# A change to a kernel

A Trainium2 kernel in raw Bass. Each change is traced through the code before it is run; then its result is given, and at the end why.

## The inputs

From the reference program:

~~~python
D_MODEL = 1024
BATCH = 1
SEQ = 512
DEPTH = 2
N_EVEN = (DEPTH + 1) // 2
N_ODD = DEPTH // 2
M_WIDTH = D_MODEL // 2
M_HEADS = 4
M_HEAD_DIM = M_WIDTH // M_HEADS
M_CONV = 4
QKV_BLOCK = 4
M_CHUNK = 64
S_WIDTH = D_MODEL // 2
S_GROUP = 16
S_GROUPS = S_WIDTH // S_GROUP
S_STATE = 64
DT_MIN = 1e-3
DT_MAX = 1e-1
IN_EVEN = 2 * M_WIDTH + S_WIDTH
MIX_EVEN = M_WIDTH + S_WIDTH
H_EXPAND = 128
H_HEADS = D_MODEL // H_EXPAND
H_WIDTH = H_HEADS * H_EXPAND
H_CHUNK = 64
IN_ODD = 4 * H_WIDTH
D_FF = -(-8 * D_MODEL // (3 * 256)) * 256
EPS = 1e-6
GRID_W = 64
CHUNK = 128
Q_BLOCK = 128
N_HEADS = 8
N_KV_HEADS = 2
HEAD_DIM = 64
GQA_GROUP = N_HEADS // N_KV_HEADS
ATTN_WIDTH = N_HEADS * HEAD_DIM
KV_WIDTH = N_KV_HEADS * HEAD_DIM
SG_HEADS = 8
SG_HEAD_DIM = 64
SG_WIDTH = SG_HEADS * SG_HEAD_DIM
MIX_WIDTH = ATTN_WIDTH + SG_WIDTH
IN_WIDTH = ATTN_WIDTH + 2 * KV_WIDTH + 2 * SG_WIDTH
D_FF_2 = 2816
CONV_W = 3
ROPE_THETA = 10000.0
_drawn_inputs = setup_inputs
def setup_inputs(seed=0):
    out = dict(first_inputs(seed))
    for name, value in second_inputs(seed + 1).items():
        if name != "x":
            out[name + "_2"] = value
    return out
def setup_inputs(seed=0):
    import zlib
    import numpy as np
    out = dict(_drawn_inputs(seed))
    spreads = {}
    factors = {'ab_conv_b': 3.871,
     'ab_a_re': 8.0,
     'ab_b_glu': 8.0,
     'c_lb_raw': 7.497,
     'q_norm_g_2': 7.096,
     'k_norm_g_2': 7.112,
     'sg_norm_g_2': 6.507,
     'sg_b_2': 3.343,
     'conv_b_2': 5.971}
    for name, (base, spread) in spreads.items():
        noise = np.random.default_rng([zlib.crc32(name.encode()), seed]).standard_normal(out[name].shape)
        drawn = base * np.exp(spread * noise) if base else spread * noise
        out[name] = __import__('jax').numpy.asarray(drawn.astype(out[name].dtype))
    for name, factor in factors.items():
        out[name] = (out[name] * factor).astype(out[name].dtype)
    return out
~~~

## The kernel

This version passes the check below. Parts that the changes do not touch are left out, as marked.

~~~python
from contextlib import ExitStack, contextmanager
import numpy as np
import concourse.bass as bass
from concourse import mybir
F32 = mybir.dt.float32
F32R = mybir.dt.float32r
ALU = mybir.AluOpType
ACT = mybir.ActivationFunctionType
AX = mybir.AxisListType
P = 128
SEQ = 512
D = 1024
KD = D // P
TT = SEQ // P
D_FF = 2816
KF = D_FF // P
# ... lines 17 to 28 left out
RING = 4
AHEAD = 4
GROUP = 3
SLAB_K = 8
DOWN = [8, 8, KF - 16]
# ... lines 34 to 50 left out
def plan_rows():
    at = 0
    for name, count in (("norm", 64), ("attn_norm", 16), ("ffn_norm", 16), ("conv_w", 16), ("conv_b", 4),
# ... lines 54 to 56 left out
                        ("sg_norm", 8), ("pad", 8), ("up_conv", 2 * 4 * 2 * KF)):
# ... lines 58 to 102 left out
        before = dict(self.seen)
# ... lines 104 to 112 left out
def program(nc, a):
    ctx = ExitStack()
    with ctx:
# ... lines 116 to 133 left out
        hid_hi = place("hid_hi", [P, KF, SEQ], F32R)
        hid_lo = place("hid_lo", [P, KF, SEQ], F32R)
# ... lines 136 to 138 left out
        shifted, ident, ones = lead[:, 0:2 * P], lead[:, P:2 * P], lead[:, 2 * P:3 * P]
# ... lines 140 to 158 left out
        lb = place("lb", [P, 8, 8])
        def m(name, shape, kb, dt=F32):
            assert M0 + 1024 * kb + 4 * int(np.prod(shape[1:])) <= M1, name
            return place(name, shape, dt, at=M0 + int(1024 * kb))
        def hm(name, shape, kb):
            assert H0 + 1024 * kb + 4 * int(np.prod(shape[1:])) <= M0, name
# ... lines 165 to 171 stand in the diff
        sq_mix = m("sq_mix", [P, KD, SEQ], 0)
        y_ffn = hm("y_ffn", [P, KD, SEQ], 0)
        sq_ffn = hm("sq_ffn", [P, KD, SEQ], 16)
        xm = m("xm", [P, 4, SEQ], 0)
        zs = m("zs", [P, 4, SEQ], 8)
        us = m("us", [P, 4, STEP, CH], 16)
# ... lines 178 to 197 left out
        s5_state = hm("s5_state", [P, GROUPS, CH], 8)
        s5_w = hm("s5_w", [P, GROUPS, CH], 16)
        s5_z = hm("s5_z", [P, GROUPS, CH], 24)
        ys_step = hm("ys_step", [P, GROUPS, CH], 16)
        ys = m("ys", [P, 4, SEQ], 64)
        gate = hm("gate", [P, 4, SEQ], 8)
# ... lines 204 to 251 left out
        prob_t = [m("prob_t0", [P, TT, SEQ], 64), m("prob_t1", [P, TT, SEQ], 26),
                  hm("prob_t2", [P, TT, SEQ], 0), hm("prob_t3", [P, TT, SEQ], 16)]
# ... lines 254 to 275 left out
        bank = [ctx.enter_context(nc.psum_tensor(f"bank{b}", [P, 512], F32)) for b in range(8)]
        us_dram = nc.dram_tensor("us_dram", [4 * P, STEP, CH], F32, kind="Internal").ap()
        ys_dram = nc.dram_tensor("ys_dram", [4 * P, STEP, CH], F32, kind="Internal").ap()
        bank_free = [sem(f"bank{b}_free") for b in range(8)]
# ... lines 280 to 286 left out
        x_turned, x_ready = sem("x_turned"), sem("x_ready")
# ... lines 288 to 291 left out
        h_scaled, h_high, h_ready, hid_ready = (sem(k) for k in ("h_scaled", "h_high", "h_ready", "hid_ready"))
# ... lines 293 to 296 left out
        def signals(name):
            return {k: sem(f"{name}_{k}") for k in ("pe_to_vector", "pe_to_scalar", "vector_to_pe",
# ... lines 299 to 317 left out
        out_turned, out_ready, out_copied, out_stored = (sem(f"out_{k}") for k in ("turned", "ready", "copied", "stored"))
        def cols(w):
            return w.rearrange("(k p) n -> p k n", p=P)
        SIZE = {"ab_in": 12, "ab_glu": 4, "ab_out": 8, "ffn1": 44, "ffn2": 24, "c_in": 32, "c_out": 8,
                "s_in": 14, "s_out": 8, "up": 44, "down": 24}
        parts = [["ab_in", "ab_glu", "ab_out"], ["ffn1", "ffn2"], ["c_in", "c_out"], ["ffn1", "ffn2"],
                 ["s_in", "s_out"], ["up", "down"], ["s_in", "s_out"], ["up", "down"]]
# ... lines 325 to 327 left out
        N_SLABS = sum(SIZE[s] for part in parts for s in part)
# ... lines 329 to 348 left out
        def _(sp):
            n = Count()
            sp.dma_start(lead[:], a["lead"]).then_inc(lead_in, 16)
            x_rows = a["x"][0].rearrange("(t p) d -> p t d", p=P)
            for half, landed in ((slice(0, D // 2), x_in), (slice(D // 2, D), x_in_rest)):
                sp.dma_start(x_tok[:, :, half], x_rows[:, :, half]).then_inc(landed, 16)
            slab = [0]
            def load(src):
                s = slab[0] % RING
                if slab[0] >= RING:
                    sp.wait_ge(lo_done, n(lo_done))
                sp.dma_start(w_raw[:, s, 0:src.shape[1]], src).then_inc(raw_full[s], 16)
                slab[0] += 1
            def stream(times, slabs, turn):
                if times > 1:
                    with n.loop(sp, times, [(lo_done, slabs)]) as i:
                        turn(i)
                    slab[0] += (times - 1) * slabs
# ... lines 367 to 374 left out
            def pairs(w, v, at):
# ... lines 376 to 380 left out
                stream(KF // 2, RING, turn)
            def deep(w):
                w = cols(w)
                def turn(i):
                    for t in range(RING):
                        for k, c in ((0, 8), (8, 8), (16, KF - 16)):
                            load(w[:, k:k + c, bass.ds(i * (RING * P) + t * P, P)])
                stream(2, RING * len(DOWN), turn)
            def first_rows():
                load_rows(sp, rows_in_fast, a["ab_conv_w"][0].rearrange("t (k p) -> (t k) p", p=P), ROWS["conv_w"])
                for i in range(2):
                    first = ROWS["up_conv"] + i * 4 * 2 * KF
                    load_rows(sp, rows_in_fast, a["conv_w_2"][i].rearrange("t (k p) -> (t k) p", p=P), first)
                    load_rows(sp, rows_in_fast, a["conv_b_2"][i].rearrange("(k p) -> k p", p=P), first + 3 * 2 * KF)
                load_rows(sp, rows_in_fast, a["sg_norm_g_2"].rearrange("l h d -> l (h d)").rearrange("l (k p) -> (l k) p", p=P),
                          ROWS["sg_norm"])
                for key, name in (("q_norm_g_2", "q_norm"), ("k_norm_g_2", "k_norm")):
                    load_twice(sp, rows_in_fast, a[key], ROWS[name])
                for key, name in (("ab_a_re", "a_re"), ("ab_a_im", "a_im")):
                    load_twice(sp, rows_in_fast, a[key][0], ROWS[name])
            def s5_parameters():
# ... lines 402 to 404 left out
                for v, (first, second) in enumerate(((b_re, b_im), (b_im, b_re))):
                    sp.dma_start(s5_b[0:STATE, v], first).then_inc(s5_in_sem, 16)
                    sp.dma_start(s5_b[STATE:P, v], second).then_inc(s5_in_sem, 16)
                for v, (first, second) in enumerate(((c_re, c_im), (c_im, c_re))):
                    sp.dma_start(s5_crow[:, v, :, 0:STATE], first).then_inc(s5_in_sem, 16)
                    sp.dma_start(s5_crow[:, v, :, STATE:P], second).then_inc(s5_in_sem, 16)
                sp.dma_start(s5_ldt[:], a["ab_log_dt"][0].partition_broadcast(P)).then_inc(s5_in_sem, 16)
# ... lines 412 to 422 left out
            def c():
                w = cols(a["c_w_in"][0])
                def turn(h):
                    for v in (0, 1, 3, 2):
                        load(w[:, :, bass.ds(h * P + v * D, P)])
# ... lines 428 to 435 left out
                    load(w[:, :, t * P:(t + 1) * P])
                plain(a["w_o_2"][i], 8)
            def conv_ffn(i):
                pairs(a["w_up_2"][i], a["w_up_2"][i], D_FF)
                deep(a["w_down_2"][i])
            for part in [ab, lambda: ffn(0), c, lambda: ffn(1), lambda: gated(0), lambda: conv_ffn(0),
# ... lines 442 to 452 stand in the diff
            load_rows(pool, gains_in, a["norm_g"].rearrange("l j (k p) -> (l j k) p", p=P), ROWS["norm"])
            def add_squares(sq, ring=KD):
                n(sq_ready, 1)
                for k in range(1, KD - 1):
                    pool.wait_ge(sq_ready, n(sq_ready))
                    if k > 1:
# ... lines 459 to 462 left out
            def add_parts(ready, parts, total, summed, squared=None):
                for j, part in enumerate(parts):
                    pool.wait_ge(ready, n(ready))
                    square = total if j == 0 else part_sq
                    ins = nc.gpsimd.tensor_tensor(square[:], part, part, ALU.mult)
# ... lines 468 to 470 left out
                    if j:
                        pool.wait_ge(done, n.now(done))
                        last = nc.gpsimd.tensor_tensor(total[:], total[:], part_sq[:], ALU.add)
                        if j == len(parts) - 1:
                            last.then_inc(summed, 1)
                        else:
                            last.then_inc(pool_part, 1)
# ... lines 478 to 510 left out
            for i in range(2):
                if i:
                    add_squares(tmp, 4)
                pool.wait_ge(x_ready, 8 * (5 + 2 * i))
# ... lines 515 to 523 left out
        def _(pe):
            n = Count()
            at = {"slab": 0, "bank": 0}
            def take(b):
                pe.wait_ge(bank_free[b], n(bank_free[b]))
                return bank[b]
            def product(hi, lo, slabs, tiles, last=None, halfway=None):
                for _ in range(tiles):
                    out = take(at["bank"] % RING)
                    kt = 0
                    for many in slabs:
                        s = at["slab"] % RING
                        pe.wait_ge(lo_done, n(lo_done))
                        for k in range(many):
                            if last and kt == sum(slabs) - 1:
                                pe.wait_ge(*last)
                            if halfway and kt == KD // 2:
                                halfway()
                            for w, v in ((w_hi, hi), (w_lo, hi), (w_hi, lo)):
                                mm = nc.tensor.matmul(out[:], w[:, s, k], v[:, kt],
                                                      start=(kt == 0 and w is w_hi and v is hi),
                                                      stop=(kt == sum(slabs) - 1 and v is lo))
                            kt += 1
                        mm.then_inc(slab_done, 1)
                        at["slab"] += 1
                    at["bank"] += 1
            def products(hi, lo, slabs, tiles, last=None):
                times = tiles // RING
                per = [(lo_done, RING * len(slabs))] + [(bank_free[b], 1) for b in range(RING)]
                if times == 1:
                    product(hi, lo, slabs, RING, last)
                    return
                with n.loop(pe, times, per):
                    product(hi, lo, slabs, RING, last)
                at["slab"] += (times - 1) * RING * len(slabs)
                at["bank"] += (times - 1) * RING
            def open_group(hi, lo, highs=None):
                outs = [take((at["bank"] + t) % RING) for t in range(GROUP)]
                slots = [(at["slab"] + t) % RING for t in range(GROUP)]
                at["slab"] += GROUP
                at["bank"] += GROUP
                def part(k, first, last):
                    pe.wait_ge(highs or h_ready, n(highs or h_ready))
                    for out, s in zip(outs, slots):
# ... lines 568 to 573 left out
                    for out, s in zip(outs, slots):
                        mm = nc.tensor.matmul(out[:], w_hi[:, s, k], lo[:, k], start=False, stop=last)
# ... lines 576 to 622 left out
            nc.tensor.transpose(take(7)[:, 0:GAINS], rows[0:GAINS, 0], ident[0:GAINS, 0:GAINS]).then_inc(gains_turned, 1)
            def turn_rows():
                for landed in (rows_in, rows_in_fast):
                    pe.wait_ge(landed, 16 * row_dmas[landed])
                for b in range(ROW_BLOCKS):
                    out = take(4 + b % 4)
                    r = block_rows(b)
                    nc.tensor.transpose(out[:, 0:r], rows[0:r, b], ident[0:r, 0:r]).then_inc(par_turned, 1)
# ... lines 631 to 785 left out
            def down():
                pe.wait_ge(hid_ready, n(hid_ready, KF - 1))
                products(hid_hi, hid_lo, DOWN, 8, (hid_ready, n(hid_ready)))
# ... lines 789 to 845 left out
            def gated(i):
# ... lines 847 to 893 left out
                product(h_hi, h_lo, [KD], 2)
# ... lines 895 to 920 left out
                def values(j, t, keys):
# ... lines 922 to 925 left out
                    q = slice(t * P, (t + 1) * P)
# ... lines 927 to 933 left out
                def spread_share(j):
                    out = take(5)
                    pe.wait_ge(share_ready, n(share_ready))
                    for t in range(TT):
                        for hh in range(2):
                            c = 8 * (j % 2) + TT * hh + t
                            mm = nc.tensor.matmul(out[HEAD * hh:HEAD * hh + HEAD, t * P:(t + 1) * P],
                                                  share[:, c:c + 1].to_broadcast([P, HEAD]), ident, start=True, stop=True)
# ... lines 942 to 946 left out
                product(h_hi, h_lo, [KD], 1)
                for u in range(UNITS):
                    out = take(6 + u % 2)
                    pe.wait_ge(exp_ready, n(exp_ready))
                    for s in range(TT):
                        mm = nc.tensor.transpose(out[:, s * P:(s + 1) * P], prob[:, u % 4, s * P:(s + 1) * P], ident)
# ... lines 953 to 967 left out
            def merge():
                first = at["bank"]
                def half(out, s, k0, k, hi, lo):
# ... lines 971 to 974 left out
                slots = [(at["slab"] + t) % RING for t in range(GROUP)]
                outs = [take((first + t) % RING) for t in range(GROUP)]
                sides = [take(4 + t) for t in range(GROUP)]
                for k in range(4):
                    pe.wait_ge(ua_split, n(ua_split))
                    for side, s in zip(sides, slots):
                        if k == 0:
                            pe.wait_ge(lo_done, n(lo_done))
                        half(side, s, 4, k, ua_hi, ua_lo)
# ... lines 984 to 991 left out
                for k in range(4):
                    pe.wait_ge(oa_split, n(oa_split))
                    for out, s in zip(outs, slots):
                        mm = half(out, s, 0, k, oa_hi, oa_lo)
                        if k == 3:
                            mm.then_inc(slab_done, 1)
                    if k == 1:
                        spreads = take(7), take((first + GROUP) % RING)
                        pe.wait_ge(inv_ready, n(inv_ready))
                        for v, out in enumerate(spreads):
                            for t in range(TT):
                                mm = nc.tensor.transpose(out[:, t * P:(t + 1) * P],
                                                         part_inv[:, TT * v + t:TT * v + t + 1].to_broadcast([P, P]), ident)
                        mm.then_inc(scale_ready, 1)
                for m_ in range(GROUP, KD):
                    s = (at["slab"] + m_) % RING
                    out = take((first + m_) % RING)
                    pe.wait_ge(lo_done, n(lo_done))
                    for k in range(4):
                        half(out, s, 0, k, oa_hi, oa_lo)
                    side = take(4 + m_ % GROUP)
                    for k in range(4):
                        mm = half(side, s, 4, k, ua_hi, ua_lo)
# ... lines 1015 to 1034 stand in the diff
            at = {"split": 0, "bank": 0}
            def split():
                if at["split"] < N_SLABS:
                    s = at["split"] % RING
                    act.wait_ge(raw_full[s], n(raw_full[s], 16))
                    nc.scalar.activation(w_hi[:, s], w_raw[:, s], ACT.Copy).then_inc(hi_done, 1)
                    at["split"] += 1
            def slab():
                act.wait_ge(slab_done, n(slab_done))
                split()
            def turns(times, slabs, body, extra=()):
                dry = at["split"] + times * slabs > N_SLABS
                k = times - dry
                if k > 1:
                    per = [(slab_done, slabs)] + [(raw_full[s], 16 * slabs // RING) for s in range(RING)] + list(extra)
                    with n.loop(act, k, per) as i:
                        body(i)
                    at["split"] += (k - 1) * slabs
                elif k:
                    body(0)
                if dry:
                    body(times - 1)
# ... lines 1057 to 1066 left out
            def deviation():
                act.wait_ge(stat_ready, n(stat_ready))
                n(pool_step, KD - 3)
                nc.scalar.activation(dev[:], bank[4][:, 0:TT], ACT.Sqrt, bias=eps[:, 0:1], scale=1.0 / D)\
                    .then_inc(std_ready, 1)
            def leave(y, sq, slabs, gain):
                first = at["bank"]
                load_root()
                def body(i):
                    for t in range(RING):
                        for _ in range(slabs - 1):
                            slab()
# ... lines 1079 to 1083 left out
                        nc.scalar.activation(y[:, k], bank[b][:].unsqueeze(1), ACT.Copy, scale=col_at("norm", i * RING + (gain + t)))\
                            .then_inc(bank_free[b], 1)
                turns(2, RING * slabs, body)
                at["bank"] += KD
                deviation()
            def project():
# ... lines 1090 to 1097 left out
                for t in range(4):
                    slab()
                    b = turned_bank()
                    nc.scalar.activation(xm[:, t], bank[b][:], ACT.Copy).then_inc(bank_free[b], 1)
                for t in range(4):
                    slab()
                for i in range(GROUPS // 4):
                    act.wait_ge(prep["pe_to_scalar"], n(prep["pe_to_scalar"]))
                    nc.scalar.activation(s5_in[:, 4 * i:4 * i + 4], bank[4 + i % 4][:].rearrange("p (g w) -> p g w", g=4),
                                         ACT.Copy).then_inc(bank_free[4 + i % 4], 1)
                act.wait_ge(prep["pe_to_scalar"], n(prep["pe_to_scalar"]))
                nc.scalar.activation(s5_k, bank[4][:].rearrange("p (g w) -> p g w", g=GROUPS), ACT.Copy)\
                    .then_inc(prep["scalar_to_pe"], 1)
                act.drain().then_inc(bank_free[4], 1)
                act.drain().then_inc(prep["scalar_to_vector"], 1)
                act.wait_ge(prep["vector_to_scalar"], n(prep["vector_to_scalar"]))
                for t in range(4):
                    b = turned_bank()
                    nc.scalar.activation(us[:, t], bank[b][:].rearrange("p (c i) -> p i c", i=STEP), ACT.Copy)\
                        .then_inc(bank_free[b], 1)
                act.drain().then_inc(us_ready, 1)
                def gate_in(t):
                    slab()
# ... lines 1121 to 1124 left out
                for j in range(STEP):
                    act.wait_ge(prep["pe_to_scalar"], n(prep["pe_to_scalar"]))
                    nc.scalar.activation(s5_conv[:, :, j], bank[5 + j % 3][:].rearrange("p (g w) -> p g w", g=GROUPS),
                                         ACT.Copy).then_inc(bank_free[5 + j % 3], 1)
# ... lines 1129 to 1136 left out
            def s5_core():
                for i in range(4):
                    act.wait_ge(s5["pe_to_scalar"], n(s5["pe_to_scalar"]))
                    nc.scalar.activation(s5_state[:, 8 * i:8 * i + 8], bank[4 + i][:].rearrange("p (g c) -> p g c", g=8),
                                         ACT.Copy).then_inc(s5["scalar_to_pe"], 1)
                for i in range(4):
                    act.wait_ge(s5["pe_to_scalar"], n(s5["pe_to_scalar"]))
                    nc.scalar.activation(ys_step[:, 8 * i:8 * i + 8], bank[i][:].rearrange("p (g c) -> p g c", g=8),
                                         ACT.Copy).then_inc(bank_free[i], 1)
                act.drain().then_inc(ys_ready, 1)
# ... lines 1147 to 1149 left out
            def s5_glu():
                for t in range(4):
                    slab()
                    nc.scalar.activation(gate[:, t], bank[turned_bank()][:], ACT.Sigmoid, bias=col("b_glu", t))\
                        .then_inc(s5["scalar_to_vector"], 1)
            def lstm_projections():
                for k in range(4):
                    for v, (dst, scale) in enumerate(((qm, 1.0), (km, float(P) ** -0.5), (vf, 1.0), (vt, 1.0))):
                        act.wait_ge(lstm["pe_to_scalar"], n(lstm["pe_to_scalar"]))
                        to = dst[:, k] if v < 3 else dst[:, k].rearrange("p t w -> p (t w)")
                        nc.scalar.activation(to, bank[4 + v][:], ACT.Copy, scale=scale).then_inc(bank_free[4 + v], 1)
                act.drain().then_inc(lstm["scalar_to_pe"], 1)
# ... lines 1162 to 1172 left out
            def lstm_heads():
                act.wait_ge(lstm["vector_to_scalar"], n(lstm["vector_to_scalar"]))
                nc.scalar.activation(rowv[:, 5], rowv[:, 4], ACT.Exp, scale=-1.0).then_inc(lstm["scalar_to_pe"], 1)
                def weights(h):
                    act.wait_ge(top_out, n(top_out))
                    nc.scalar.activation(neg_top[:], bank[4][:], ACT.Copy).then_inc(top_in, 1)
# ... lines 1179 to 1182 left out
                for h in range(M_HEADS):
                    act.wait_ge(lstm["pe_to_scalar"], n(lstm["pe_to_scalar"]))
                    nc.scalar.activation(num_sq[:], bank[3][:], ACT.Square).then_inc(lstm["scalar_to_pe"], 1)
                    nc.scalar.activation(lstm_v[:, h % 2], bank[3][:], ACT.Copy, scale=col("mh_gain", h)).then_inc(bank_free[3], 1)
# ... lines 1187 to 1206 left out
            def high_of_scaled():
                for k in range(KD):
                    act.wait_ge(h_scaled, n(h_scaled))
                    nc.scalar.activation(h_hi[:, k], tmp[:, k % 4], ACT.Copy).then_inc(h_high, 1)
            def enter(gain):
                for k in range(KD):
                    act.wait_ge(x_ready, n(x_ready))
                    nc.scalar.activation(h_hi[:, k], x[:, k], ACT.Copy, scale=col(gain[0], gain[1] + k)).then_inc(h_high, 1)
# ... lines 1215 to 1227 left out
            def c():
# ... lines 1229 to 1236 left out
                def turn(gemm, mixer):
                    if gemm:
                        sigmoid(0)
                    if mixer:
                        act.wait_ge(hgrn["pe_to_scalar"], n(hgrn["pe_to_scalar"]))
                        nc.scalar.activation(c_it[:].rearrange("p t w -> p (t w)"), bank[4][:], ACT.Copy).then_inc(bank_free[4], 1)
                        act.wait_ge(hgrn["pe_to_scalar"], n(hgrn["pe_to_scalar"]))
                        nc.scalar.activation(c_kt[:].rearrange("p t w -> p (t w)"), bank[7][:], ACT.Copy).then_inc(bank_free[7], 1)
                        act.drain().then_inc(hgrn["scalar_to_pe"], 1)
# ... lines 1246 to 1251 left out
                    if gemm:
# ... lines 1253 to 1258 left out
                        slab()
# ... lines 1260 to 1273 left out
            def gated(i):
                if i == 0:
                    enter(("attn_norm", 0))
                for t in IN_ORDER:
# ... lines 1278 to 1284 left out
                    slab()
                    b = turned_bank()
                    act.wait_ge(bank_scaled, n(bank_scaled))
                    if t < 5:
                        nc.scalar.activation(qk_sq[:, t], bank[b][:], ACT.Square).then_inc(qk_squared, 1)
                        nc.scalar.activation(qa[:, t], bank[b][:], ACT.Copy, scale=col("q_norm" if t < 4 else "k_norm", i))\
                            .then_inc(bank_free[b], 1)
                        if t == 3:
                            act.drain().then_inc(qk_in, 1)
                    elif t == 5:
                        nc.scalar.activation(va[:], bank[b][:], ACT.Copy).then_inc(bank_free[b], 1)
                        act.drain().then_inc(v_in, 1)
# ... lines 1297 to 1299 left out
                    for j in {11: (0, 1), 12: (2,), 13: (3,)}.get(t, ()):
                        act.wait_ge(q_roped, n(q_roped))
                        for hh in range(2):
                            r = slice(HEAD * hh, HEAD * hh + HEAD)
                            nc.scalar.activation(q_parts[r, 2 * j + hh], qa[r, j], ACT.Copy).then_inc(q_high, 1)
                    if t == 13:
                        act.drain().then_inc(vv_in, 1)
                        act.wait_ge(v_turned, n(v_turned))
                        nc.scalar.activation(v_tok[:].rearrange("p t w -> p (t w)"), bank[5][:], ACT.Copy).then_inc(bank_free[5], 1)
                        act.drain().then_inc(v_copied, 1)
                        for v in range(2):
                            act.wait_ge(sgw_turned, n(sgw_turned))
                            nc.scalar.activation(sgw_t[:, 4 * v:4 * v + 4].rearrange("p h w -> p (h w)"), bank[6 + v][:],
                                                 ACT.Copy).then_inc(bank_free[6 + v], 1)
                        act.drain().then_inc(sgw_copied, 1)
                    if t == 6:
                        for v in range(TT):
                            act.wait_ge(vv_turned, n(vv_turned))
                            nc.scalar.activation(prob_t[0][:, v], bank[4 + v][:], ACT.Square)
                            nc.scalar.activation(vv_tok[:, v], bank[4 + v][:], ACT.Copy).then_inc(bank_free[4 + v], 1)
                        act.drain().then_inc(vv_copied, 1)
# ... lines 1321 to 1323 left out
                def exps(u):
# ... lines 1325 to 1332 left out
                    if u >= UNITS - LOOK:
                        act.drain().then_inc(bank_free[b], 1)
                def gated_high(j):
                    act.wait_ge(gated_ready, n(gated_ready))
                    nc.scalar.activation(ua_hi[:, j], ua[:, j], ACT.Copy, scale=col("sg_gain", 4 * i + j)).then_inc(ua_high, 1)
                def head_high(j):
                    act.wait_ge(oa_ready, n(oa_ready))
                    nc.scalar.activation(oa_hi[:, j], oa[:], ACT.Copy, scale=col("attn_gain", 4 * i + j)).then_inc(oa_high, 1)
                exps(0)
                slab()
                exps(1)
                for u in range(UNITS):
# ... lines 1345 to 1350 left out
                    if u not in BY_VECTOR:
                        act.wait_ge(prob_turned, UNITS * i + u + 1)
                        nc.scalar.activation(prob_t[h % 4][:, :, t * P:(t + 1) * P],
                                             bank[6 + u % 2][:].rearrange("p (s w) -> p s w", s=TT),
                                             ACT.Copy).then_inc(bank_free[6 + u % 2], 1)
                        act.drain().then_inc(copied_by_scalar, 1)
# ... lines 1357 to 1366 left out
            def stay(slabs, gain, sq, ring=KD):
                if slabs > 1:
                    load_root()
                for k in range(KD):
                    for _ in range(slabs - 1):
                        slab()
                    slab()
                    act.wait_ge(x_ready, n(x_ready))
                    nc.scalar.activation(h_hi[:, k], x[:, k], ACT.Copy, scale=col(gain[0], gain[1] + k)).then_inc(h_high, 1)
                    if k >= ring:
                        act.wait_ge(pool_step, n.now(pool_step) + max(1, k - ring))
# ... lines 1378 to 1383 stand in the diff
                def body(j):
                    for p in range(2):
                        for v in range(2):
                            slab()
                            act.wait_ge(bank_scaled, n(bank_scaled))
                            k = j * 2 + (p + v * KF + base)
                            nc.scalar.activation(tmp[:, 2 * p + v], bank[(first + 2 * p + v) % RING][:], ACT.Identity,
                                                 scale=col_at("up_conv", k + 2 * KF), bias=col_at("up_conv", k + 6 * KF))\
                                .then_inc(act_for_dve, 1)
                        act.wait_ge(dve_for_act, n(dve_for_act))
                        nc.scalar.activation(tmp[:, 2 * p], tmp[:, 2 * p], ACT.Silu).then_inc(act_for_dve, 1)
                turns(KF // 2, RING, body, [(dve_for_act, 2), (bank_scaled, RING)])
                at["bank"] += 2 * KF
# ... lines 1397 to 1406 stand in the diff
            load_root()
            for _ in range(AHEAD):
                split()
# ... lines 1410 to 1420 stand in the diff
            at = {"split": 0, "bank": 0}
            def split():
                if at["split"] < N_SLABS:
                    s = at["split"] % RING
                    dve.wait_ge(hi_done, n(hi_done))
                    nc.vector.tensor_tensor(w_lo[:, s], w_raw[:, s], w_hi[:, s].bitcast(F32), ALU.subtract).then_inc(lo_done, 1)
                    at["split"] += 1
            def turns(times, slabs, body, extra=()):
                dry = at["split"] + times * slabs > N_SLABS
                k = times - dry
                if k > 1:
                    with n.loop(dve, k, [(slab_done, slabs), (hi_done, slabs)] + list(extra)) as i:
                        body(i)
                    at["split"] += (k - 1) * slabs
                elif k:
                    body(0)
                if dry:
                    body(times - 1)
# ... lines 1439 to 1443 left out
            def own(ins, s):
                ins.then_inc(s, 1)
                n(s)
            def flag(s):
                dve.drain().then_inc(s, 1)
# ... lines 1449 to 1462 left out
            def parts_of_h(srcs, k0):
# ... lines 1464 to 1466 left out
                for j, src in enumerate(srcs):
                    own(nc.vector.tensor_tensor(h_lo[:, k0 + j], src, h_hi[:, k0 + j].bitcast(F32), ALU.subtract), h_ready)
                settle(h_ready)
            def normal_x(gain):
                def low(k):
                    dve.wait_ge(h_high, n(h_high))
                    own(nc.vector.tensor_tensor(h_lo[:, k], tmp[:, k % 4], h_hi[:, k].bitcast(F32), ALU.subtract), h_ready)
                inverse()
                for k in range(KD):
                    if k >= 4:
                        settle(h_ready)
                    own(nc.vector.scalar_tensor_tensor(tmp[:, k % 4], x[:, k], col(gain[0], gain[1] + k), bank[5][:],
# ... lines 1479 to 1487 left out
            def low_of_x(k, gain):
                own(nc.vector.scalar_tensor_tensor(h_lo[:, k], x[:, k], col(gain[0], gain[1] + k), h_hi[:, k].bitcast(F32),
                                                   ALU.mult, ALU.subtract), h_ready)
            def add_normal_h(y, next_gain):
                def term(k):
                    tt(bank[6 + k % 2][:], y[:, k], bank[5][:], ALU.mult)
                def add(k):
                    settle()
                    own(nc.vector.tensor_tensor(x[:, k], x[:, k], bank[6 + k % 2][:], ALU.add), x_ready)
# ... lines 1497 to 1514 left out
            def scaled_tile(then_split=True):
                dve.wait_ge(slab_done, n(slab_done))
                b = at["bank"] % RING
                own(nc.vector.tensor_tensor(bank[b][:], bank[b][:], inv_all, ALU.mult), bank_scaled)
# ... lines 1519 to 1521 left out
            def only_split(slabs):
                for _ in range(slabs):
                    split()
                    n(slab_done)
            def leave(slabs):
                def body(i):
                    only_split(RING * slabs)
                turns(2, RING * slabs, body)
                at["bank"] += KD
            def s5_prepare():
# ... lines 1532 to 1600 left out
                for m_ in (1, 2, 4):
                    def last(t):
                        return t[:, m_:m_ + 1].to_broadcast([P, m_, GROUPS])
# ... lines 1604 to 2024 left out
            def gated(i):
# ... lines 2026 to 2094 left out
                def last_tile():
                    dve.wait_ge(slab_done, n(slab_done))
                    b = at["bank"] % RING
                    own(nc.vector.tensor_tensor(ua[:, 3], bank[b][:], inv_all, ALU.mult), bank_scaled)
# ... lines 2099 to 2101 left out
                def maxima(u):
# ... lines 2103 to 2107 left out
                    own(nc.vector.tensor_scalar(shift[:, c:c + 1], top_score[:, c:c + 1], -1.0, head_scale[:, k:k + 1],
                                                ALU.mult, ALU.mult), max_ready)
                def shares(j):
                    b = slice(8 * (j % 2), 8 * (j % 2) + 8)
                    dve.wait_ge(exp_ready, UNITS * i + 2 * TT * (j + 1))
                    own(nc.vector.reciprocal(share[:, b], total[:, b]), share_ready)
# ... lines 2114 to 2117 left out
                def head_out(j):
# ... lines 2119 to 2123 left out
                    own(nc.vector.tensor_tensor(oa[:], bank[b][:], share_all[:], ALU.mult), oa_ready)
                    flag(bank_free[b])
                def head_low(j):
                    dve.wait_ge(oa_high, n(oa_high))
                    own(nc.vector.scalar_tensor_tensor(oa_lo[:, j], oa[:], col("attn_gain", 4 * i + j), oa_hi[:, j].bitcast(F32),
                                                       ALU.mult, ALU.subtract), oa_split)
                def gated_low(j):
                    dve.wait_ge(ua_high, n(ua_high))
                    own(nc.vector.scalar_tensor_tensor(ua_lo[:, j], ua[:, j], col("sg_gain", 4 * i + j), ua_hi[:, j].bitcast(F32),
# ... lines 2133 to 2136 left out
                for u in range(UNITS):
                    if u in BY_VECTOR:
                        h, t = u // TT, u % TT
                        dve.wait_ge(prob_turned, UNITS * i + u + 1)
                        own(nc.vector.tensor_copy(prob_t[h % 4][:, :, t * P:(t + 1) * P],
# ... lines 2142 to 2145 left out
                    if u - 1 in MIX_AT:
# ... lines 2147 to 2154 left out
                        own(nc.vector.tensor_tensor(ua[:, j], ua[:, j], mixed[:], ALU.mult), gated_ready)
# ... lines 2156 to 2171 left out
            def add_merged(gain):
# ... lines 2173 to 2182 left out
                def low(k):
                    dve.wait_ge(h_high, n(h_high))
                    low_of_x(k, gain)
                for k in range(KD):
# ... lines 2187 to 2195 left out
                    tt(t0, t0, t1, ALU.add)
                    settle()
                    own(nc.vector.tensor_tensor(x[:, k], x[:, k], t0, ALU.add), x_ready)
                    at["bank"] += 1
                    if k:
                        low(k - 1)
# ... lines 2202 to 2212 stand in the diff
                    own(nc.vector.tensor_tensor(x[:, k], x[:, k], bank[b][:], ALU.add), x_ready)
                    flag(bank_free[b])
                    at["bank"] += 1
                    if gain and k == KD - 1:
                        low(k - 1)
                        low(k)
                        settle(h_ready)
                    elif gain and k:
                        low(k - 1)
                    split()
            def conv_ffn(i):
                first = at["bank"]
                base = i * 8 * KF
                def body(j, before=None):
                    for p in range(2):
                        for v in range(2):
                            b = (first + 2 * p + v) % RING
                            k = j * 2 + (p + v * KF + base)
# ... lines 2231 to 2236 left out
                            own(nc.vector.tensor_tensor(bank[b][:], bank[b][:], inv_all, ALU.mult), bank_scaled)
# ... lines 2238 to 2243 left out
                            ins = nc.vector.scalar_tensor_tensor(c_[:, 0:SEQ - 1], bank[b][:, 1:SEQ],
                                                                 col_at("up_conv", k + 4 * KF), c_[:, 0:SEQ - 1], ALU.mult, ALU.add)
# ... lines 2246 to 2255 left out
                        ts(hid_hi[:, kk], tmp[:, 2 * p + 1:2 * p + 2], 1.0, None, ALU.mult, None)
                        settle()
                        own(nc.vector.tensor_tensor(hid_lo[:, kk], tmp[:, 2 * p + 1:2 * p + 2], hid_hi[:, kk].bitcast(F32),
                                                    ALU.subtract), hid_ready)
                        settle(hid_ready)
                body(0, late_inverse)
                turns(KF // 2 - 1, RING, lambda j: body(j + 1),
                      [(act_for_dve, 6), (bank_scaled, RING), (vector_step, 10), (hid_ready, 2)])
                at["bank"] += 2 * KF
# ... lines 2265 to 2268 left out
            for k in range(KD):
# ... lines 2270 to 2273 left out
                own(dve.drain(), x_ready)
            at["bank"] += KD
            dve.wait_ge(gains_turned, 1)
            step(nc.vector.tensor_copy(par[:, 0:GAINS], bank[7][:, 0:GAINS]))
            settle()
            flag(bank_free[7])
            for _ in range(AHEAD):
                split()
# ... lines 2282 to 2292 stand in the diff
          "attn_norm_g_2", "w_in_2", "q_norm_g_2", "k_norm_g_2", "sg_norm_g_2", "sg_w_2", "sg_b_2", "attn_out_g_2",
          "sg_out_g_2", "w_o_2", "ffn_norm_g_2", "w_up_2", "conv_w_2", "conv_b_2", "w_down_2"]
def kernel(**inputs):
    import concourse.bacc as bacc
    from concourse.bass_utils import run_bass_kernel_spmd
    nc = bacc.Bacc("TRN2", target_bir_lowering=False, num_devices=1)
# ... lines 2299 to 2301 left out
    aps["out"] = nc.dram_tensor("out_x", (1, SEQ, D), F32, kind="ExternalOutput").ap()
# ... lines 2303 to 2305 left out
~~~

## The check

Each version is built for the chip and then run in the instruction-level simulator with its race detector on. The run must end, and the outputs must be finite and agree with the reference within bounds. A version can fail by a data race, a semaphore race, a deadlock, NaN or inf, wrong values, a read of memory that it has not written, or a refusal by the build. The simulator fills memory that was never written with NaN and refuses most reads of bytes that still belong to an earlier tile.

## Change 1, to the kernel above

~~~diff
--- before.py
+++ after.py
@@ -165,7 +165,7 @@
             return place(name, shape, F32, at=H0 + int(1024 * kb))
         x_tok = m("x_tok", [P, TT, D], 0)
         rows = m("rows", [P, ROW_BLOCKS, P], 16)
-        out_tok = m("out_tok", [P, TT, D], 0)
+        out_tok = hm("out_tok", [P, TT, D], 0)
         sq_ab = m("sq_ab", [P, KD, SEQ], 56)
         sq_in = m("sq_in", [P, KD, SEQ], 64)
         y_mix = m("y_mix", [P, KD, SEQ], 64)
@@ -442,11 +442,13 @@
                          lambda: gated(1), lambda: conv_ffn(1)]:
                 part()
             out = a["out"][0].rearrange("(t p) d -> p t d", p=P)
-            for t in range(TT):
-                sp.wait_ge(out_ready, t + 1)
-                sp.wait_ge(out_copied, t + 1)
-                sp.dma_start(out[:, t], out_tok[:, t]).then_inc(out_stored, 16)
-            sp.wait_ge(out_stored, 16 * TT)
+            for v in range(2):
+                half = slice(512 * v, 512 * v + 512)
+                for t in range(0, TT, 2):
+                    sp.wait_ge(out_ready, 2 * v + t // 2 + 1)
+                    sp.wait_ge(out_copied, 2 * v + t // 2 + 1)
+                    sp.dma_start(out[:, t:t + 2, half], out_tok[:, t:t + 2, half]).then_inc(out_stored, 16)
+            sp.wait_ge(out_stored, 16 * 4)
         @block.gpsimd
         def _(pool):
             n = Count()
@@ -1015,20 +1017,28 @@
                     mm.then_inc(slab_done, 1)
                 at["slab"] += KD
                 at["bank"] += KD
+            def turn_out(v):
+                outs = [take(4 + t) for t in range(TT)]
+                for k in range(4):
+                    pe.wait_ge(x_ready, KD * len(parts) + 4 * v + k + 1)
+                    for t in range(TT):
+                        mm = nc.tensor.transpose(outs[t][:, k * P:(k + 1) * P], x[:, 4 * v + k, t * P:(t + 1) * P], ident)
+                        if k == 3:
+                            mm.then_inc(out_turned, 1)
             def conv_ffn(i):
                 enter(sq_w[:, KD - 1])
                 products(h_hi, h_lo, [KD], 2 * KF - RING)
-                down()
+                if i == 0:
+                    down()
+                else:
+                    pe.wait_ge(hid_ready, n(hid_ready, KF - 1))
+                    product(hid_hi, hid_lo, DOWN, 6, (hid_ready, n(hid_ready)))
+                    turn_out(0)
+                    product(hid_hi, hid_lo, DOWN, 2)
             for part in [ab, lambda: ffn(0), c, lambda: ffn(1), lambda: gated(0), lambda: conv_ffn(0),
                          lambda: gated(1), lambda: conv_ffn(1)]:
                 part()
-            pe.wait_ge(x_ready, KD * (1 + len(parts)))
-            for t in range(TT):
-                for v in range(2):
-                    out = take(4 + (2 * t + v) % 4)
-                    for k in range(4):
-                        mm = nc.tensor.transpose(out[:, k * P:(k + 1) * P], x[:, 4 * v + k, t * P:(t + 1) * P], ident)
-                    mm.then_inc(out_turned, 1)
+            turn_out(1)
         @block.scalar
         def _(act):
             n = Count()
@@ -1378,6 +1388,11 @@
                     nc.scalar.activation(sq[:, k % ring], x[:, k], ACT.Square).then_inc(sq_ready, 1)
                 at["bank"] += KD
                 deviation()
+            def copy_out(v):
+                for t in (1, 3):
+                    act.wait_ge(out_turned, TT * v + t + 1)
+                    nc.scalar.activation(out_tok[:, t, 512 * v:512 * v + 512], bank[4 + t][:], ACT.Copy).then_inc(bank_free[4 + t], 1)
+                    act.drain().then_inc(out_copied, 1)
             def conv_ffn(i):
                 first = at["bank"]
                 base = i * 8 * KF
@@ -1397,10 +1412,11 @@
                 if i == 0:
                     stay(3, ("attn_norm", 8), tmp, 4)
                 else:
-                    def last(_):
-                        for _ in range(RING * 3):
-                            slab()
-                    turns(2, RING * 3, last)
+                    for _ in range(6 * 3):
+                        slab()
+                    copy_out(0)
+                    for _ in range(2 * 3):
+                        slab()
                     at["bank"] += KD
             act.wait_ge(eps_ready, 1)
             squares(x, sq_ab, x_ready)
@@ -1410,11 +1426,7 @@
             for part in [ab, lambda: ffn(0), c, lambda: ffn(1), lambda: gated(0), lambda: conv_ffn(0),
                          lambda: gated(1), lambda: conv_ffn(1)]:
                 part()
-            for t in range(TT):
-                b = 5 + 2 * t % 4
-                act.wait_ge(out_turned, n(out_turned, 2))
-                nc.scalar.activation(out_tok[:, t, 512:1024], bank[b][:], ACT.Copy).then_inc(bank_free[b], 1)
-                act.drain().then_inc(out_copied, 1)
+            copy_out(1)
         @block.vector
         def _(dve):
             n = Count()
@@ -2202,11 +2214,18 @@
                     if k == KD - 1:
                         low(k)
                         settle(h_ready)
+            def copy_out(v):
+                for t in (0, 2):
+                    dve.wait_ge(out_turned, TT * v + t + 1)
+                    own(nc.vector.tensor_copy(out_tok[:, t, 512 * v:512 * v + 512], bank[4 + t][:]), out_ready)
+                    flag(bank_free[4 + t])
             def add_result(slabs, gain):
                 def low(k):
                     dve.wait_ge(h_high, n(h_high))
                     low_of_x(k, gain)
                 for k in range(KD):
+                    if k == 6 and not gain:
+                        copy_out(0)
                     only_split(slabs - 1)
                     b = at["bank"] % RING
                     dve.wait_ge(slab_done, n(slab_done))
@@ -2282,11 +2301,7 @@
             for part in [ab, lambda: ffn(0), c, lambda: ffn(1), lambda: gated(0), lambda: conv_ffn(0),
                          lambda: gated(1), lambda: conv_ffn(1)]:
                 part()
-            for t in range(TT):
-                b = 4 + 2 * t % 4
-                dve.wait_ge(out_turned, n(out_turned, 2) - 1)
-                own(nc.vector.tensor_copy(out_tok[:, t, 0:512], bank[b][:]), out_ready)
-                flag(bank_free[b])
+            copy_out(1)
 _NAMES = ["x", "norm_g", "ab_w_in", "ab_conv_w", "ab_conv_b", "ab_wq", "ab_wk", "ab_wv", "ab_w_if", "ab_b_if", "ab_mh_gain",
           "ab_skip", "ab_a_re", "ab_a_im", "ab_log_dt", "ab_b_re", "ab_b_im", "ab_c_re", "ab_c_im", "ab_d", "ab_w_glu",
           "ab_b_glu", "ab_w_out", "c_w_in", "c_lb_raw", "c_g_gain", "c_w_out", "ffn_w1", "ffn_w3", "ffn_w2",
~~~

### Trace

1. The diff, hunk by hunk.
   - `out_tok` moves from `m(..., 0)` to `hm(..., 0)`, still [P, 4, 1024] F32, 16 KiB per partition.
   - SP: four stores of `out[:, t:t + 2, half]`, waits on `out_ready` and `out_copied`, final wait at 64.
   - PE: new `turn_out(v)` on banks 4 to 7, `x_ready` and `out_turned`. In `conv_ffn(1)`, `down()` becomes 6 tiles, `turn_out(0)`, 2 tiles. The old tail becomes `turn_out(1)`.
   - ACT: new `copy_out(v)` for t = 1, 3. The last part's `turns(2, 12, last)` becomes 18 slabs, `copy_out(0)`, 6 slabs. The tail becomes `copy_out(1)`.
   - DVE: new `copy_out(v)` for t = 0, 2, called at `k == 6 and not gain` and at the tail.

2. Does `out_tok` at H0 fit, and are its bytes dead? `y_ffn = hm("y_ffn", [P, KD, SEQ], 0)` has 8·512·4 = 16384 bytes at the same offset, and `out_tok` has 4·1024·4 = 16384, so the assert in `hm` gives the same answer. The move matters because the first copies now run while tiles 6 and 7 still read `hid_hi` and `hid_lo`. The placement of hid is not printed, but `leave` writes a `y` tile on ACT while the slabs of a product are still running, and `y_ffn` is the FFN's tile, so this range is built to be written beside a down product reading hid. If H0 holds `h_hi` and `h_lo`, their last reads are in `products(h_hi, h_lo, [KD], 2 * KF - RING)`, before the down product on PE's queue. The copies wait for `out_turned`, incremented by a later PE matmul, and the Trainium skill's TensorE page states that matmuls start and complete in program order. In `conv_ffn(1)` no `stay` runs and `low` is under `gain`, so no new `h_hi` or `h_lo` is written. The range is free.

3. Does `x_ready` reach the values waited for? The start gives 8 increments (`own(dve.drain(), x_ready)`) and each of 8 parts gives 8. The old wait `KD * (1 + len(parts))` is 72, the final total. Before the last part it is 64. For v = 0 the waits are 65, 66, 67, 68, which DVE posts at k = 0 to 3 on the instruction writing `x[:, k]`. For v = 1 they are 69 to 72, and `x[:, 4 * v + k]` is the tile counted each time. No tile of `x` is written later.

4. Can the early turn make a cycle? PE runs tiles 0 to 5, consuming 18 slabs, then waits for 68.
   - ACT's 18 `slab()` calls need `slab_done` for those 18, and none needs `turn_out(0)`.
   - DVE's k = 0 to 5 each take `only_split(2)`, one wait on `slab_done` and one `split()`, so 18 slabs as well. The last `split()` needs `hi_done` from ACT's 18th slab, which ACT issues before `copy_out(0)`.
   - With four splits ahead, the 18th completion yields down slab 21, below 24, so the split is not skipped. SP has loaded it after the `lo_done` of slab 17, an earlier split.
   - Tiles 4 and 5 take banks freed at k = 0 and 1. Thus 68 arrives at k = 3 without any copy.
   - Afterwards, `out_turned` rises to 4, both copiers proceed, and tiles 6 and 7 use slabs 18 to 23; slabs 22 and 23 are split by DVE's `only_split(2)` at k = 6, after its copies, which need only the finished turns.
   
   No cycle is left.

5. Do the slab counts survive the unrolling? Old ACT: `dry` is true, since this is the last part, so two bodies of 12, 24 calls without a loop. New: 18 + 6 = 24. Old PE: a loop of 2 × 4 tiles; new: 6 + 2 tiles, with `product` itself advancing `at["slab"]` by 3 and `at["bank"]` by 1 per tile. The `hid_ready` waits are KF − 1 then one more, exactly as in `down()`. The second product omits `last`, but PE has already waited for all KF in tile 0. Bank rotation remains common to PE and DVE.

6. Are banks 4 to 7 taken properly? The first `take(4 + t)` for each bank uses the next `bank_free` count, as the old tail's first four did. Could one of those releases come only after DVE's k = 6? The visible uses for this part, the deviation read of bank 4 and `late_inverse` passed to `body(0, late_inverse)`, come before the down product; some releases are in left-out lines. In `add_result` the printed lines touch only `bank[b]` with `b = at["bank"] % RING`, banks 0 to 3. The second takes, in `turn_out(1)`, are released by `flag(bank_free[4])` and `flag(bank_free[6])` on DVE, and by `.then_inc(bank_free[4 + t], 1)` for 5 and 7 on ACT. One release per take.

7. Does each copier read a finished bank? At k = 3, PE increments after t = 0, 1, 2, 3, so `out_turned` equals 4v + t + 1 when bank 4 + t holds all four columns. DVE waits 1 and 3, then 5 and 7; ACT waits 2 and 4, then 6 and 8. While DVE reads bank 4, PE may write banks 5 to 7, never bank 4. Transposes start and overwrite, so interleaving across the four banks carries no accumulation. The collision rule of the PSUM page is met by bank.

8. Are the new operands legal? DVE and ACT read fp32 PSUM and write fp32 SBUF, each with one PSUM input; the transposes use the old operands, F32 `x` and `ident`. DVE and ACT write different t rows.

9. Do the stores see complete data? `out_ready` is 1 at (v=0, t=0), 2 at (0, 2), 3 at (1, 0), 4 at (1, 2). `out_copied` is 1 at (0, 1), 2 at (0, 3), then 3 and 4. SP waits for 1, 2, 3, 4 on both, so rows t and t + 1 of that half are done. Column (4v + k)·128 equals 512v + 128k, matching `x` tile 4v + k. The v = 1 copies write columns 512 to 1023 while stores of columns 0 to 511 may be in flight: disjoint bytes. Four DMAs share `out_stored`, but the only wait is the full total of 64, which the DMA page's warning about partial counts permits.

10. Does `not gain` fire elsewhere? The matching ACT `stay` passes `("attn_norm", 8)` for i == 0, a truthy tuple; the calls of `add_result` are left out, but a missing gain fits only the part with no following normalization.

11. Weighing: no fault is found. The riskiest new access is the copy into `out_tok` at H0 during the down product; it closes by `out_turned`, raised after the last reads of h on PE. The riskiest wait is PE's 68, which DVE posts at k = 3 ahead of `copy_out(0)`. What remains open is the left-out releases of banks 4 to 7. The forecast is a pass.

Verdict before the run: it passes the check (chance of passing: 88 in 100).

### Result

The version passed the check.

## Why change 1 passed

A near version failed with a data race:

~~~text
RaceCondition: Single-core race (core 0)
WRITE(out_tok_73) without proper synchronization with prior op READ(hid_hi_55) which is PE instruction #10460, but this WRITE is only synchronized with PE instructions through #10455.
Prior Instruction I-8125 :  PE Matmult out=[dt.float32@bank2_set:[[512, 128], [1, 512]]] in=[dt.float32r@hid_hi_55_set:[[11264, 128], [1, 512]], dt.float32r@w_lo_51_set+2048:[[4096, 128], [1, 128]]] start_tensor_calc=False stop_tensor_calc=False tile_size=(128, 128) tile_position=(0, 0) 
[cut]
~~~

From that version to this one:

~~~diff
--- before.py
+++ after.py
@@ -166,5 +166,5 @@
         x_tok = m("x_tok", [P, TT, D], 0)
         rows = m("rows", [P, ROW_BLOCKS, P], 16)
-        out_tok = m("out_tok", [P, TT, D], 0)
+        out_tok = hm("out_tok", [P, TT, D], 0)
         sq_ab = m("sq_ab", [P, KD, SEQ], 56)
         sq_in = m("sq_in", [P, KD, SEQ], 64)
~~~

The place most likely to break was where `out_tok` lies. The change runs `copy_out(0)` while `product(hid_hi, hid_lo, DOWN, 2)` is still to come, so the copies on ACT and DVE overlap the last two down tiles on PE. The copiers wait only for `out_turned`, which PE raises in `turn_out(0)`, before those two tiles; nothing orders the copies after the tiles' reads of `hid_hi`.

`out_tok = hm("out_tok", [P, TT, D], 0)` keeps this right: it puts the 16384 bytes at H0, where `y_ffn` also lies, and away from the hid tiles.

The near version differs only in `m("out_tok", [P, TT, D], 0)`. Its message names WRITE(out_tok_73) against READ(hid_hi_55) by PE instruction #10460, with the write synchronized only through #10455. So at M0 `out_tok` shares bytes with `hid_hi`, and the read is one that PE issues after the point the copier waited for. Likely that point is the `out_turned` increment of `turn_out(0)` and the read belongs to `product(hid_hi, hid_lo, DOWN, 2)`; the message fits this but does not name the loop. In the old kernel every copy followed the turns after all eight tiles, which protected the same placement.

On a chip. No chip run of this version is shown, and a pass in the simulator leaves that open.

The trace in hindsight. The forecast was right. Step 2 decided it: it asked whether the H0 bytes are dead and noted that the copies run while tiles 6 and 7 read `hid_hi` and `hid_lo`. Its claim that H0 is clear of hid rested on the use of `y_ffn`, since the placement of hid is left out; the near version's message shows the M0 range does overlap `hid_hi`, and the pass shows H0 has no such race. "If H0 holds `h_hi` and `h_lo`" was a guess. Step 6's doubt over left-out `bank_free` releases is settled by the pass, and step 10 rested on left-out calls. The counts 68, 72, 18 + 6 and 64 recount correctly.

To carry over. When copies out are moved ahead of the last matmuls of a product, check that their destination shares no bytes with the operands those matmuls still read, because a semaphore raised by an earlier PE instruction does not cover later reads.
